# A change to a kernel

A Trainium2 kernel in Tile. Each change is traced through the code before it is run; then its result is given, and at the end why.

## The inputs

From the reference program:

~~~python
D_MODEL = 1024
BATCH = 1
SEQ = 1024
DEPTH = 1
N_HEADS = 16
HEAD_DIM = D_MODEL // N_HEADS
D_ATTN = N_HEADS * HEAD_DIM
BLOCK_Q = 128
SB_SCALE = HEAD_DIM ** -0.5
POOL_WINDOWS = (2, 4, 8, 16)
N_POOL_GROUPS = len(POOL_WINDOWS)
D_POOL = D_MODEL
POOL_GROUP_DIM = D_POOL // N_POOL_GROUPS
SPLITS = (D_ATTN, D_ATTN, D_ATTN, D_ATTN, D_POOL, D_POOL, D_MODEL, D_MODEL)
IN_COLS = sum(SPLITS)
EPS = 1e-6
kernel_name = "hybrid_stickbreak_pool_block"
_drawn_inputs = setup_inputs
def setup_inputs(seed: int = 0) -> dict:
    key = jax.random.key(seed)
    ks = jax.random.split(key, 13)
    f32 = jnp.float32
    nrm = lambda k, shape, s: jax.random.normal(k, shape, f32) * s
    return {
        "x": nrm(ks[0], (BATCH, SEQ, D_MODEL), 1.0),
        "c": nrm(ks[1], (BATCH, D_MODEL), 1.0),
        "norm_gain": 1.0 + nrm(ks[2], (DEPTH, D_MODEL), 0.05),
        "w_ada": nrm(ks[3], (DEPTH, D_MODEL, 3 * D_MODEL), 0.5 * D_MODEL ** -0.5),
        "b_ada": nrm(ks[4], (DEPTH, 3 * D_MODEL), 0.01),
        "w_in": nrm(ks[5], (DEPTH, D_MODEL, IN_COLS), D_MODEL ** -0.5),
        "pool_w": nrm(ks[6], (DEPTH, N_POOL_GROUPS, POOL_GROUP_DIM, POOL_GROUP_DIM), POOL_GROUP_DIM ** -0.5),
        "pool_scale": 1.0 + nrm(ks[7], (DEPTH, D_POOL), 0.1),
        "w_branch_a": nrm(ks[8], (DEPTH, D_ATTN, D_MODEL), D_ATTN ** -0.5),
        "w_branch_b": nrm(ks[9], (DEPTH, D_POOL, D_MODEL), D_POOL ** -0.5),
        "w_out": nrm(ks[10], (DEPTH, D_MODEL, D_MODEL), D_MODEL ** -0.5),
        "final_gain": 1.0 + nrm(ks[11], (D_MODEL,), 0.05),
    }
def setup_inputs(seed=0):
    import zlib
    import numpy as np
    out = dict(_drawn_inputs(seed))
    spreads = {}
    factors = {'norm_gain': 5.294, 'b_ada': 8.0, 'pool_scale': 5.329}
    for name, (base, spread) in spreads.items():
        noise = np.random.default_rng([zlib.crc32(name.encode()), seed]).standard_normal(out[name].shape)
        drawn = base * np.exp(spread * noise) if base else spread * noise
        out[name] = __import__('jax').numpy.asarray(drawn.astype(out[name].dtype))
    for name, factor in factors.items():
        out[name] = (out[name] * factor).astype(out[name].dtype)
    return out
~~~

## The kernel

This version passes the check below.

~~~python
from contextlib import ExitStack
from itertools import cycle
import concourse.bass as bass
import concourse.tile as tile
from concourse import mybir
from concourse._compat import with_exitstack
from concourse.masks import make_identity
F32 = mybir.dt.float32
F32R = mybir.dt.float32r
AF = mybir.ActivationFunctionType
ALU = mybir.AluOpType
PSUM = bass.MemoryType.PSUM
P = 128
D = 1024
S = 1024
KB = D // P
NP = 8
QUANTA = (70,) * 8
GATES = (0, 1, 2, 1, 2, 1, 1, 2)
HT_ORDER = ((0, 0), (0, 2), (1, 0), (1, 2), (0, 1), (0, 3), (1, 1), (1, 3))
LEAD = {0: 3, 1: 3, 2: 3, 3: 3}
NBE = (4, 4)
SHARE = (7,) * 8
DEPTH = 2
FIRST = (32, 30)
Z_TAGS = ("z",)
BANKS = {"pj": 2, "z": 2, "av": 2, "tr": 2}
NWT = 4
PLAIN = 8
LO_V = (1, 1, 1, 1, 1, 1, 1, 0)
LO_PB = (1, 1, 1, 1, 1, 1, 2, 2)
DIFFS = {1: 0, 4: 1, 7: 2, 10: 3}
HD = 64
LOAD_WO = (0, 0, 0, 1, 1, 2, 2, 2)
WHOLE, G2 = 2, 1
BUSY = 10
EPS = 1e-6
WINDOWS = (2, 4, 8, 16)
CQ, CK, CV, CZA, CU, CZB, CMA, CMB = (8 * i for i in range(8))
@with_exitstack
def block_kernel(ctx, tc, a, out):
    nc = tc.nc
    v, act, gp = nc.vector, nc.scalar, nc.gpsimd
    def pool(name, **kw):
        return tc.tile_pool(name=name, bufs=1, reuse_waits="tile", **kw)
    const = ctx.enter_context(pool("const"))
    big = ctx.enter_context(pool("big"))
    wts = ctx.enter_context(pool("wts"))
    dram = ctx.enter_context(tc.tile_pool(name="dram", bufs=1, space=bass.MemoryType.DRAM))
    psp = ctx.enter_context(tc.tile_pool(name="psp", bufs=2, space=PSUM))
    def bank(tag, name):
        return psp.tile([P, 512], F32, tag=tag, bufs=BANKS[tag], name=name)
    ga_d = dram.tile([NP, P, S], F32, name="ga_d")
    sa_d = dram.tile([KB, P, S], F32, name="sa_d")
    g_d = dram.tile([1, D], F32, name="g_d")
    v_d = dram.tile([NP, P, 8, 4 * HD], F32, name="v_d")
    sb_d = dram.tile([KB, P, S], F32, name="sb_d")
    pb_d = dram.tile([KB, P, S], F32, name="pb_d")
    u_d = dram.tile([KB, P, S], F32, name="u_d")
    wl_d = dram.tile([5 * KB, P, D], F32, name="wl_d")
    ident = const.tile([P, P], F32, name="ident")
    make_identity(nc, ident)
    ones = const.tile([P, P], F32, name="ones")
    gp.memset(ones, 1.0)
    mhalf = const.tile([P, 8], F32, name="mhalf")
    gp.memset(mhalf, -0.5)
    vecs = const.tile([P, 40], F32, name="vecs")
    nc.sync.dma_start(vecs, a["vecs"])
    c_v, gain_v, psc_v = vecs[:, 0:8], vecs[:, 8:16], vecs[:, 16:24]
    bada_v = vecs[:, 24:40]
    pinned = [False]
    def order(op):
        def issue(*args, **kw):
            ins = op(*args, **kw)
            if pinned[0]:
                tc.keep_in_program_order(ins)
        return issue
    mm = order(nc.tensor.matmul)
    def transpose(dst, src):
        order(nc.tensor.transpose)(dst, src, ident)
    def split(src, shape, pl, tag, bufs, hi_eng, lo_eng, name):
        hl = pl.tile([shape[0], 2] + list(shape[1:]), F32R, tag=tag, bufs=bufs, name=name)
        hi, lo = hl[:, 0], hl[:, 1]
        copy_to(hi_eng, hi, src)
        lo_eng.tensor_tensor(lo, src, hi.bitcast(F32), op=ALU.subtract)
        return hi, lo
    def copy_to(eng, dst, src):
        if eng is act:
            act.copy(dst, src)
        elif eng is gp:
            gp.tensor_scalar(dst, src, 1.0, 0.0, op0=ALU.mult, op1=ALU.add)
        else:
            v.tensor_copy(dst, src)
    def load_w(src, name, hi_eng, lo_eng):
        raw = wts.tile([P, KB, P], F32, tag="raw", bufs=2, name=name + "_raw")
        nc.sync.dma_start(raw.rearrange("p k c -> p (k c)"), src)
        return split(raw, [P, KB, P], wts, "whl", 2, hi_eng, lo_eng, name)
    tiles = []
    gates = [c + j for j in range(KB) for c in (CMA, CMB)]
    for p in range(NP):
        tiles += [CK + p, CQ + p] + [gates.pop(0) for _ in range(GATES[p])] + [CZA + p]
    tiles += gates
    early_lo = iter(range(PLAIN, len(tiles)))
    def make_lo(pl, n, tag=None):
        for _ in range(n):
            i = next(early_lo)
            if tag:
                raw, hi = (pl.tile([P, D], t_, tag=tag, bufs=5, name=f"l{i}_{n_}") for n_, t_ in (("raw", F32), ("hi", F32R)))
            else:
                raw = pl.tile([P, D], F32, tag="lraw", bufs=3, name=f"l{i}_raw")
                hi = pl.tile([P, D], F32R, tag="lhi", bufs=1, name=f"l{i}_hi")
            nc.sync.dma_start(raw, a["w_in"][tiles[i]])
            act.copy(hi, raw)
            v.tensor_sub(raw.bitcast(F32R), raw, hi.bitcast(F32))
            nc.sync.dma_start(wl_d[i], raw)
    def load_parts(i, name):
        if i < PLAIN:
            return load_w(a["w_in"][tiles[i]], name, act, gp)
        raw = wts.tile([P, KB, P], F32, tag="raw", bufs=2, name=name + "_raw")
        nc.sync.dma_start(raw.rearrange("p k c -> p (k c)"), a["w_in"][tiles[i]])
        hl = wts.tile([P, 2, KB, P], F32R, tag="whl", bufs=2, name=name)
        nc.sync.dma_start(hl[:, 1].rearrange("p k c -> p (k c)").bitcast(F32), wl_d[i])
        act.copy(hl[:, 0], raw)
        return hl[:, 0], hl[:, 1]
    def mm3(ps, whl, mhl, kbs, mov, first=True, last=True):
        (wh, wl), (mh, ml) = whl, mhl
        n = len(kbs)
        for i, kb in enumerate(kbs):
            for j, (w, m) in enumerate(((wh, mh), (wh, ml), (wl, mh))):
                mm(
                    ps, w[:, kb], mov(m, kb),
                    start=first and i == 0 and j == 0, stop=last and i == n - 1 and j == 2,
                )
    hT = big.tile([P, 2, KB, S], F32R, tag="hm", bufs=1, name="hT")
    h_hi, h_lo = hT[:, 0], hT[:, 1]
    def hmov(sh):
        return lambda m, kb: m[:, kb, sh * 512:sh * 512 + 512]
    def project(ct, name, use, he, le):
        whl = load_w(a["w_in"][ct], name, he, le)
        for sh in range(2):
            ps = bank("pj", f"{name}_{sh}")
            mm3(ps, whl, (h_hi, h_lo), range(KB), hmov(sh))
            use(sh, ps)
    def sigmoid_out(pl, bufs, dst, name):
        def use(sh, ps):
            sg = pl.tile([P, 512], F32, tag="sg", bufs=bufs, name=f"{name}_sg{sh}")
            tc.keep_in_program_order(act.activation(sg, ps, AF.Sigmoid))
            act.dma_start(dst[:, sh * 512:sh * 512 + 512], sg)
        return use
    def copy_out(pl, bufs, dst, name):
        def use(sh, ps):
            sg = pl.tile([P, 512], F32, tag="sg", bufs=bufs, name=f"{name}_sg{sh}")
            act.copy(sg, ps)
            act.dma_start(dst[:, sh * 512:sh * 512 + 512], sg)
        return use
    early = ExitStack()
    first = early.enter_context(pool("first", side="right"))
    with pool("init") as init:
        sig = const.tile([P, 8], F32, name="csig")
        act.activation(sig, c_v, AF.Sigmoid)
        sc = const.tile([P, 8], F32, name="csilu")
        v.tensor_mul(sc, c_v, sig)
        affb = const.tile([P, 8], F32, name="affb")
        v.scalar_tensor_tensor(affb, bada_v[:, 8:16], 1.0, gain_v, ALU.add, ALU.mult)
        crow = init.tile([P, D], F32, tag="vjunk", bufs=1, name="crow")[0:1]
        nc.sync.dma_start(crow, a["c_row"])
        scb = init.tile([P, D], F32, name="scb")
        idle = bank("av", "idle")
        for _ in range(BUSY):
            mm(idle[:, :P], ones, ident, start=True, stop=True)
        def spread():
            crows = [bank("tr", f"crow{hf}") for hf in range(2)]
            for hf in range(2):
                mm(crows[hf], ones[0:1, :], crow[:, hf * 512:hf * 512 + 512], start=True, stop=True)
            for hf in range(2):
                sigb = init.tile([P, 512], F32, tag="hf", bufs=2, name=f"sigb{hf}")
                order(act.activation)(sigb, crows[hf], AF.Sigmoid)
                order(v.tensor_mul)(scb[:, hf * 512:hf * 512 + 512], crows[hf], sigb)
        mods = init.tile([P, KB, 2], F32, name="mods")
        mod = [mods[:, kb] for kb in range(KB)]
        xe = [init.tile([P, D + 1], F32, name=f"x{sb}") for sb in range(4)]
        for x_ in xe:
            gp.memset(x_[:, D:], (EPS * D) ** 0.5)
        xs = [x_[:, :D] for x_ in xe]
        def load(dst, src):
            tc.keep_in_program_order(nc.sync.dma_start(dst, src))
        def load_x(sb):
            if sb in (4, 6):
                pr = init.tile([P, 2, D], F32, tag="wa", bufs=3, name=f"x{sb}")
                xs.extend([pr[:, 0], pr[:, 1]])
            load(xs[sb], a["x"][sb * P:(sb + 1) * P, :])
        stats = {}
        def square_x(sb):
            st = stats[sb] = init.tile([P, 4], F32, tag="st", bufs=4, name=f"st{sb}")
            junk = init.tile([P, D + 1], F32, tag="junk", bufs=1, name=f"junk{sb}")[:, :D + (sb < 4)]
            order(act.activation)(junk, xs[sb] if sb > 3 else xe[sb], AF.Square, scale=D ** -0.5, accum_out=st[:, 0:1])
            if sb > 3:
                gp.tensor_scalar(st[:, 0:1], st[:, 0:1], 1.0, EPS, op0=ALU.mult, op1=ALU.add)
            gp.tensor_tensor(st[:, 2:3], st[:, 0:1], mhalf[:, 0:1], op=ALU.pow)
        def scale_x(sb, cl=slice(0, D)):
            order(v.tensor_scalar_mul)(xs[sb][:, cl], xs[sb][:, cl], stats[sb][:, 2:3])
        was = {}
        def load_mod(kb, parts=(slice(0, 2),)):
            if kb not in was:
                was[kb] = init.tile([P, 2, D], F32, tag="wa", bufs=3, name=f"wa{kb}")
            for i in parts:
                load(was[kb][:, i].rearrange("p k c -> p (k c)"), a["w_mod"][kb][:, i.start * D:i.stop * D])
        accs_m = {}
        def modulation(kb, parts_=(0, 1)):
            wa = was[kb]
            if kb not in accs_m:
                accs_m[kb] = init.tile([P, 2], F32, tag="acc", bufs=2, name=f"acc{kb}")
            acc = accs_m[kb]
            for i in parts_:
                vj = init.tile([P, D], F32, tag="vjunk", bufs=1, name=f"mj{kb}_{i}")
                order(v.scalar_tensor_tensor)(vj, wa[:, i], 1.0, scb, ALU.mult, ALU.mult, accum_out=acc[:, i:i + 1])
                if kb == 0 and i == 0:
                    order(v.tensor_add)(mod[0][:, 0:1], acc[:, 0:1], bada_v[:, 0:1])
                elif kb == 0:
                    order(v.scalar_tensor_tensor)(mod[0][:, 1:2], acc[:, 1:2], gain_v[:, 0:1], affb[:, 0:1], ALU.mult, ALU.add)
                elif i == 0:
                    order(act.activation)(mod[kb][:, 0:1], acc[:, 0:1], AF.Identity, bias=bada_v[:, kb:kb + 1])
                else:
                    order(act.activation)(mod[kb][:, 1:2], acc[:, 1:2], AF.Identity, bias=affb[:, kb:kb + 1], scale=gain_v[:, kb:kb + 1])
            if parts_[-1] == 1:
                del was[kb]
        xts = {}
        def turn_x(sh, kb):
            pt = xts[sh, kb] = bank(("tr", "av")[kb % 2], f"xt{sh}_{kb}")
            for i in range(4):
                transpose(pt[:, i * P:(i + 1) * P], xs[4 * sh + i][:, kb * P:(kb + 1) * P])
        def make_h(sh, kb, lo_eng):
            hf = init.tile([P, 512], F32, tag="hf", bufs=2, name=f"hf{sh}_{kb}")
            order(act.activation)(hf, xts.pop((sh, kb)), AF.Identity, bias=mod[kb][:, 0:1], scale=mod[kb][:, 1:2])
            sl = slice(sh * 512, sh * 512 + 512)
            order(act.copy)(h_hi[:, kb, sl], hf)
            lows[kb] = hf
            if lo_eng:
                low_h(sh, kb, lo_eng)
        lows = {}
        def low_h(sh, kb, lo_eng):
            hf, sl = lows.pop(kb), slice(sh * 512, sh * 512 + 512)
            order(lo_eng.tensor_sub)(h_lo[:, kb, sl], hf, h_hi[:, kb, sl].bitcast(F32))
        NA = 6
        tags = ("pj", "pj", "z", "z", "av", "tr")
        wg, maps, halves = {}, {}, {}
        def load_map(g):
            maps[g] = init.tile([P, 2, 256], F32, tag="praw", bufs=2, name=f"praw{g}")
            load(maps[g], a["pool_w"][g].rearrange("(k p) d -> p k d", p=P))
        def load_half(g, hf, raw=None):
            if raw is None:
                raw = wts.tile([P, D], F32, tag="raw", bufs=2, name=f"wt{g}_{hf}_raw")
            load(raw, a["w_ut"][g, hf])
            halves[g, hf] = raw.rearrange("p (c k) -> p c k", c=2)
        def split_map(g):
            hl = init.tile([P, 2, 2, 256], F32R, tag="phl", bufs=1, name=f"phl{g}")
            order(act.copy)(hl[:, 0], maps[g])
            order(v.tensor_sub)(hl[:, 1], maps[g], hl[:, 0].bitcast(F32))
            maps[g] = hl
        def split_half(g, hf):
            raw = halves[g, hf]
            hl = halves[g, hf] = wts.tile([P, 2, 2, 512], F32R, tag="whl", bufs=2, name=f"wt{g}_{hf}")
            order(act.copy)(hl[:, 0], raw)
            order(v.tensor_sub)(hl[:, 1], raw, hl[:, 0].bitcast(F32))
        def mapped(g, q, tag):
            if g not in wg:
                wg[g] = first.tile([P, 2, KB, 256], F32R, tag="wg", bufs=4, name=f"wg{g}")
            ps = bank(tag, f"wm{g}_{q}")
            th, ml = halves[g, q // 2], maps[g]
            for e in range(2):
                ks = slice((2 * q + e) % 4 * P, (2 * q + e) % 4 * P + P)
                pairs = [(th[:, cb, ks], ml[:, cb]) for cb in range(2)] if g < WHOLE else [
                    (th[:, i, cb, ks], ml[:, j, cb]) for i, j in ((0, 0), (0, 1), (1, 0)) for cb in range(2)]
                for n, (l, r) in enumerate(pairs):
                    mm(ps[:, e * 256:e * 256 + 256], l, r, start=n == 0, stop=n == len(pairs) - 1)
            def out(which=(0, 1)):
                dst = wg[g][:, :, 2 * q:2 * q + 2].rearrange("p i k d -> p i (k d)")
                if 0 in which:
                    order(act.copy)(dst[:, 0], ps)
                if 1 in which:
                    order(v.tensor_sub)(dst[:, 1], ps, dst[:, 0].bitcast(F32))
            return out
        def parts(i):
            sl = slice(i % 2 * P, i % 2 * P + P)
            return wg[i // 2][:, 0, :, sl], wg[i // 2][:, 1, :, sl]
        use = [copy_out(first, 2, u_d[i], f"u{i}") for i in range(KB)]
        load_half(0, 0)
        load_map(0)
        load_half(0, 1)
        load_x(0)
        load_map(1)
        t1 = wts.tile([P, 2, KB * P], F32, tag="whl", bufs=2, name="wt1")
        load_half(1, 0, t1[:, 0])
        load_x(1)
        load_mod(0, [slice(0, 1)])
        load_x(2)
        load_mod(0, [slice(1, 2)])
        load_x(3)
        load_half(1, 1, t1[:, 1])
        load_mod(1)
        load_mod(2)
        pinned[0] = True
        hi, lo_ = (0,), (1,)
        m00 = mapped(0, 0, "pj")
        square_x(0)
        m00(hi)
        m00(lo_)
        m01 = mapped(0, 1, "pj")
        m01(hi)
        spread()
        scale_x(0)
        m01(lo_)
        m02 = mapped(0, 2, "z")
        square_x(1)
        m02()
        scale_x(1)
        m03 = mapped(0, 3, "z")
        modulation(0, (0,))
        m03()
        square_x(2)
        m10 = mapped(1, 0, "pj")
        m10(hi)
        m11 = mapped(1, 1, "pj")
        modulation(0, (1,))
        load_mod(3)
        load_map(2)
        for hf in range(2):
            load_half(2, hf)
        square_x(3)
        scale_x(2, slice(0, P))
        m10(lo_)
        m11(hi)
        scale_x(3, slice(0, P))
        m11(lo_)
        turn_x(0, 0)
        m12 = mapped(1, 2, "av")
        scale_x(2, slice(P, D))
        scale_x(3, slice(P, D))
        make_h(0, 0, None)
        m13 = mapped(1, 3, "tr")
        turn_x(0, 1)
        m12(hi)
        modulation(1)
        load_mod(4)
        low_h(0, 0, v)
        m13(hi)
        m12(lo_)
        make_h(0, 1, None)
        m13(lo_)
        whl = {i: parts(i) for i in range(4)}
        accs = [bank(tags[i], f"ua{i}") for i in range(4)]
        h = (h_hi, h_lo)
        sl = slice(0, 512)
        def cast(g, hf):
            raw = halves[g, hf]
            hl = halves[g, hf] = wts.tile([P, 2, 2, 512], F32R, tag="whl", bufs=2, name=f"wt{g}_{hf}")
            order(act.copy)(hl[:, 0], raw)
            return lambda: order(v.tensor_sub)(hl[:, 1], raw, hl[:, 0].bitcast(F32))
        def cast_map(g):
            raw = maps[g]
            hl = maps[g] = init.tile([P, 2, 2, 256], F32R, tag="phl", bufs=1, name=f"phl{g}")
            order(act.copy)(hl[:, 0], raw)
            return lambda: order(v.tensor_sub)(hl[:, 1], raw, hl[:, 0].bitcast(F32))
        def modulate(kb):
            modulation(kb)
            if kb + 3 < KB:
                load_mod(kb + 3)
        pend = {}
        for kb in range(KB):
            new = kb == 4
            if new:
                for i in (4, 5):
                    whl[i] = parts(i)
                    accs.append(bank(tags[i], f"ua{i}"))
            todo = [(i, k) for i in range(len(accs)) for k in range(0 if i > 3 and new else kb, kb + 1)]
            for n, (i, k) in enumerate(todo):
                mm(accs[i], whl[i][0][:, k], h_hi[:, k, sl], start=k == 0, stop=False)
                mm(accs[i], whl[i][1][:, k], h_hi[:, k, sl], start=False, stop=False)
            if kb + 2 < KB:
                turn_x(0, kb + 2)
            if kb == 2:
                pend["map"]()
                pend["a"]()
                low_h(0, 3, v)
                pend["b"] = cast(2, 1)
                m20, m21 = (mapped(2, q, ("av", "tr")[q]) for q in (0, 1))
                m20(hi)
                modulate(4)
                pend["b"]()
                m20(lo_)
                m21(hi)
                m21(lo_)
            elif kb + 2 < KB:
                modulate(kb + 2)
            if kb + 1 < KB and kb != 2:
                low_h(0, kb + 1, v)
            for i, k in todo:
                mm(accs[i], whl[i][0][:, k], h_lo[:, k, sl], start=False, stop=k == KB - 1)
            if kb == 1:
                pend["map"] = cast_map(2)
            if kb + 2 < KB:
                make_h(0, kb + 2, None)
            if kb == 1:
                pend["a"] = cast(2, 0)
            if kb == 3:
                m22, m23 = (mapped(2, q, ("av", "tr")[q % 2]) for q in (2, 3))
                m22()
                m23()
                load_map(3)
                for hf in range(2):
                    load_half(3, hf)
            if kb == KB - 2:
                for sb in range(4, 8):
                    load_x(sb)
                split_map(3)
                for hf in range(2):
                    split_half(3, hf)
                for sb in range(4, 8):
                    square_x(sb)
                    scale_x(sb)
        for q in range(4):
            mapped(3, q, ("av", "tr")[q % 2])()
        for i in (6, 7):
            whl[i] = parts(i)
        pinned[0] = False
        for i in range(NA):
            use[i](0, accs[i])
        for i in range(NA, KB):
            ps = bank("pj", f"u{i}_0")
            mm3(ps, whl[i], h, range(KB), hmov(0))
            use[i](0, ps)
        for kb in range(KB):
            turn_x(1, kb)
            make_h(1, kb, v)
    invn = const.tile([P, 16], F32, name="invn")
    for j in range(16):
        gp.memset(invn[:, j:j + 1], 1.0 / (16 - j))
    dhls = {}
    def make_d(j):
        win = WINDOWS[j // 2]
        u = dif.tile([P, S + 16], F32, tag="u", bufs=2, name=f"u{j}")
        v.memset(u[:, S:], 0.0)
        nc.sync.dma_start(u[:, :S], u_d[j])
        cur, n, step = u, S + 16, 1
        while step < win:
            nxt = dif.tile([P, S + 16], F32, tag="win", bufs=2, name=f"win{j}_{step}")
            n -= step
            v.tensor_add(nxt[:, :n], cur[:, :n], cur[:, step:step + n])
            cur, step = nxt, 2 * step
        t0 = S - win + 1
        d = dif.tile([P, S], F32, tag="d", bufs=5, name=f"d{j}")
        v.scalar_tensor_tensor(d[:, :t0], cur[:, :t0], 1.0 / win, u[:, :t0], ALU.mult, ALU.subtract)
        tl = dif.tile([P, 16], F32, tag="tl", bufs=2, name=f"tl{j}")
        v.tensor_mul(tl[:, :win - 1], cur[:, t0:S], invn[:, 16 - win + 1:])
        v.tensor_sub(d[:, t0:], tl[:, :win - 1], u[:, t0:S])
        dhls[j] = d
    with pool("vp") as vp:
        def load_wv(hf, k2):
            raw = wts.tile([P, 2, 512], F32, tag="raw", bufs=2, name=f"wv{hf}_{k2}_raw")
            nc.sync.dma_start(raw.rearrange("p k c -> p (k c)"), a["w_v"][hf, k2])
            return split(raw, [P, 2, 512], vp, "wv", 6, act, v, f"wv{hf}_{k2}")
        wv = [[load_wv(0, k2) for k2 in range(4)]]
        for i in reversed(range(KB)):
            ps = bank("pj", f"u{i}_1")
            mm3(ps, whl[i], h, range(KB), hmov(1))
            use[i](1, ps)
            make_lo(vp, 1)
        early.close()
        diffs = ExitStack()
        dif = diffs.enter_context(pool("dif", side="right"))
        for hf in range(2):
            if hf == 0:
                wv.append([load_wv(1, k2) for k2 in range(4)])
            for sb in range(8):
                ss = slice(sb * P, (sb + 1) * P)
                ps = bank("pj", f"v{sb}_{hf}")
                for kb in range(KB):
                    hh, hl = h_hi[:, kb, ss], h_lo[:, kb, ss]
                    wh, wl = (w[:, kb % 2] for w in wv[hf][kb // 2])
                    for n, (l, w) in enumerate(((hh, wh), (hh, wl), (hl, wh))):
                        mm(ps, l, w, start=kb == 0 and n == 0, stop=kb == KB - 1 and n == 2)
                vo = dif.tile([P, 8, 2, HD], F32R, tag="vo", bufs=3, name=f"vo{sb}_{hf}")
                pv = ps.rearrange("p (h d) -> p h d", d=HD)
                act.copy(vo[:, :, 0], pv)
                v.tensor_sub(vo[:, :, 1], pv, vo[:, :, 0].bitcast(F32))
                nc.sync.dma_start(
                    v_d[4 * hf:4 * hf + 4, :, sb].rearrange("n p c -> p n c"),
                    vo.rearrange("p (n h) i d -> p n (h i d)", h=2).bitcast(F32),
                )
                make_lo(vp, LO_V[sb])
                if 8 * hf + sb in DIFFS:
                    make_d(DIFFS[8 * hf + sb])
    with pool("pb") as pb:
        gb = pb.tile([P, 2, KB, S], F32R, name="gb")
        for j in range(KB):
            if j not in dhls:
                make_d(j)
            zs = [pb.tile([P, 512], F32, tag="zs", bufs=3, name=f"zs{j}_{sh}") for sh in range(2)]
            def silu(sh, ps):
                z, sl = zs[sh], slice(sh * 512, sh * 512 + 512)
                act.activation(z, ps, AF.Sigmoid)
                v.tensor_mul(z, ps, z)
                v.scalar_tensor_tensor(z, dhls[j][:, sl], psc_v[:, j:j + 1], z, ALU.mult, ALU.mult)
                act.copy(gb[:, 0, j, sl], z)
                v.tensor_sub(gb[:, 1, j, sl], z, gb[:, 0, j, sl].bitcast(F32))
            project(CZB + j, f"wzb{j}", silu, act, v)
            del dhls[j]
        gacc, bg = (dif.tile([P, S + 16], F32, tag="u", bufs=2, name=n)[:, :D] for n in ("gacc", "bg"))
        nc.sync.dma_start(bg, a["b_gate"].broadcast_to([P, D]))
        for j in range(KB):
            sm = [pb.tile([P, 512], F32, tag="zs", bufs=3, name=f"sm{j}_{sh}") for sh in range(2)]
            whl = load_w(a["w_branch_b"][j], f"wb{j}", v, gp)
            wg = wts.tile([P, D], F32, tag="raw", bufs=2, name=f"wg{j}")
            nc.sync.dma_start(wg, a["w_gate"][j * P:(j + 1) * P, :])
            if j == 0:
                v.tensor_scalar_mul(gacc, wg, sc[:, 0:1])
            else:
                v.scalar_tensor_tensor(gacc, wg, sc[:, j:j + 1], gacc, ALU.mult, ALU.add)
            for sh in range(2):
                ps = bank("pj", f"pb{j}_{sh}")
                mm3(ps, whl, (gb[:, 0], gb[:, 1]), range(KB), hmov(sh))
                act.copy(sm[sh], ps)
                nc.sync.dma_start(pb_d[j][:, sh * 512:sh * 512 + 512], sm[sh])
            make_lo(dif, LO_PB[j], "d")
        for hf in range(2):
            sl = slice(hf * 512, hf * 512 + 512)
            ps = bank("z", f"gate{hf}")
            mm(ps, ones, gacc[:, sl], start=True, stop=True)
            v.tensor_add(bg[:, sl], ps, bg[:, sl])
        nc.sync.dma_start(g_d, bg[0:1, :])
    diffs.close()
    logits = ExitStack()
    atz = logits.enter_context(pool("atz", side="right"))
    with pool("at") as at:
        pair = {}
        klz = [atz.tile([P, 2, S], F32R, name=f"kl{i}") for i in range(2)]
        for t_ in klz:
            for h in range(2):
                gp.memset(t_[64 * (1 - h):64 * (1 - h) + 64, h].bitcast(F32), 0.0)
        def pair_tiles(p, use):
            def tile_(tag, shape, dt=F32R, pl=atz):
                return pl.tile([P] + shape, dt, tag=tag, bufs=2, name=f"{tag}_{p}")
            if use is use_k:
                pair[p] = dict(kh=tile_("kh", [2, S]), kl=klz[p % 2])
            elif use is use_q:
                pair[p]["q"] = [tile_(f"q{h}", [S]) for h in range(2)]
            elif use is use_za:
                pair[p].update(vv=tile_("vv", [8, 2, 2, HD], pl=at), za=tile_("za", [S], F32, at))
        def half(h):
            return slice(64 * h, 64 * h + 64)
        def use_q(p, sh, ps):
            qs, sl = pair[p]["q"], slice(sh * 512, sh * 512 + 512)
            for h in range(2):
                r, o = half(h), half(1 - h)
                act.copy(qs[h][r, sl], ps[r])
                v.tensor_sub(qs[h][o, sl], ps[r], qs[h][r, sl].bitcast(F32))
        def use_k(p, sh, ps):
            kh, kl, sl = pair[p]["kh"], pair[p]["kl"], slice(sh * 512, sh * 512 + 512)
            for h in range(2):
                r, o = half(h), half(1 - h)
                act.copy(kh[r, h, sl], ps[r])
                v.tensor_sub(kl[r, h, sl], ps[r], kh[r, h, sl].bitcast(F32))
                act.dma_start(kh[o, h, sl].bitcast(F32), kh[r, h, sl].bitcast(F32))
        def load_v(p):
            nc.sync.dma_start(pair[p]["vv"].rearrange("p b h i d -> p (b h i d)").bitcast(F32), v_d[p].rearrange("p b c -> p (b c)"))
        def use_za(p, sh, ps):
            z = pair[p]["za"][:, sh * 512:sh * 512 + 512]
            act.activation(z, ps, AF.Sigmoid)
            v.tensor_mul(z, ps, z)
        def projections():
            todo = []
            gates = [(c + j, j, d_) for j in range(KB) for c, d_ in ((CMA, sa_d), (CMB, sb_d))]
            for p in range(NP):
                todo += [(CK + p, p, use_k), (CQ + p, p, use_q)]
                todo += [gates.pop(0) for _ in range(GATES[p])]
                todo.append((CZA + p, p, use_za))
            todo += gates
            ws = {}
            def load(i):
                if i < len(todo) and i not in ws:
                    ct = todo[i][0]
                    assert ct == tiles[i]
                    ws[i] = load_parts(i, f"w{ct}_{i}")
            for i, (ct, p, use) in enumerate(todo):
                load(i)
                load(i + 1)
                pair_tiles(p, use)
                if use is use_za:
                    load_v(p)
                gate = use not in (use_k, use_q, use_za)
                if gate:
                    out_ = sigmoid_out(at, 3, use[p], f"m{ct}")
                for sh in range(2):
                    ps = bank("pj", f"p{ct}_{sh}")
                    for kb in range(KB):
                        wh, wl = ws[i]
                        for n, (w, m) in enumerate(((wh, h_hi), (wh, h_lo), (wl, h_hi))):
                            mm(ps, w[:, kb], m[:, kb, sh * 512:sh * 512 + 512], start=kb == 0 and n == 0, stop=kb == KB - 1 and n == 2)
                        if kb < KB - 1:
                            yield (ct, sh, kb)
                    if gate:
                        out_(sh, ps)
                    else:
                        use(p, sh, ps)
                    yield (ct, sh, KB - 1)
                del ws[i]
        def load_ga(sh, ps):
            ga = []
            for p in ps:
                r_ = fing.tile([P, 512], F32, tag="gr", bufs=3, name=f"gr{sh}_{p}")
                ins = (act if sh == 0 else nc.sync).dma_start(r_, ga_d[p][:, sh * 512:sh * 512 + 512])
                if sh == 1:
                    tc.keep_in_program_order(ins)
                g_ = fing.tile([P, 2, 512], F32R, tag="ga", bufs=12, name=f"ga{sh}_{p}")
                act.copy(g_[:, 0], r_)
                v.tensor_sub(g_[:, 1], r_, g_[:, 0].bitcast(F32))
                ga.append(g_)
            return ga
        unit_rows = {}
        z_tags = cycle(Z_TAGS)
        def z_items(u):
            p, h, t = u
            st = pair[p]
            rows = unit_rows[u] = []
            for qb in (2 * t, 2 * t + 1):
                n0 = qb * P
                W = S - n0
                om = atz.tile([P, S], F32, tag="om", bufs=2, name=f"om{p}_{h}_{qb}")
                g = t // 2
                be = at.tile([P, S - 512 * g], F32, tag=f"be{g}", bufs=NBE[g], name=f"be{p}_{h}_{qb}")
                nch = (W + 511) // 512
                b0 = 0
                for i in range(nch):
                    n = -(-((W - b0) // P) // (nch - i)) * P
                    zp = bank(next(z_tags), f"z{p}_{h}_{qb}_{i}")
                    ks, qsl = slice(n0 + b0, n0 + b0 + n), slice(n0, n0 + P)
                    mm(zp[:, :n], st["q"][h][:, qsl], st["kh"][:, h, ks], start=True, stop=False)
                    mm(zp[:, :n], st["q"][h][:, qsl], st["kl"][:, h, ks], start=False, stop=True)
                    act.activation(om[:, b0:b0 + n], zp[:, :n], AF.Sigmoid, scale=-0.125)
                    act.activation(be[:, b0:b0 + n], zp[:, :n], AF.Sigmoid, scale=0.125)
                    b0 += n
                    if i == 0:
                        for tl, fill in ((om, 1.0), (be, 0.0)):
                            gp.affine_select(out=tl[:, :P], in_=tl[:, :P], pattern=[[1, P]], compare_op=ALU.is_gt, fill=fill, base=0, channel_multiplier=-1)
                    if i == nch - 1:
                        v.tensor_tensor_scan(om[:, :W], om[:, :W], om[:, :W], 1.0, ALU.mult, ALU.min)
                        v.tensor_mul(be[:, 1:W], be[:, 1:W], om[:, :W - 1])
                        rows.append(be)
                    yield
        def turn(u, kp):
            p, h, t = u
            rows, k0 = unit_rows[u], 2 * t
            pt = bank("tr", f"wt{p}_{h}_{t}_{kp}")
            blocks, off = [], 0
            for kb in (2 * kp, 2 * kp + 1):
                qn = min(2, kb - k0 + 1)
                for i in range(qn):
                    col = (kb - k0 - i) * P
                    transpose(pt[:, off + i * P:off + (i + 1) * P], rows[i][:, col:col + P])
                blocks.append((kb, off, qn * P))
                off += qn * P
            wt = at.tile([P, 2, 512], F32R, tag="wt", bufs=NWT, name=f"wt{p}_{h}_{t}_{kp}")
            act.copy(wt[:, 0, :off], pt[:, :off])
            v.tensor_sub(wt[:, 1, :off], pt[:, :off], wt[:, 0, :off].bitcast(F32))
            return wt, blocks if kp > t else blocks[::-1]
        def product(u, kp, wt, blocks):
            p, h, t = u
            vv = pair[p]["vv"]
            if kp == t:
                avs[u] = bank("av", f"av{p}_{h}_{t}").rearrange("p (a q) -> p a q", a=2)
            for j, (kb, o, n) in enumerate(blocks):
                mm(
                    avs[u][:, :, :n], vv[:, kb, h].rearrange("p a d -> p (a d)"), wt[:, :, o:o + n],
                    start=kp == t and j == 0, stop=kp == 3 and j == 1,
                )
        def finish(u):
            p, h, t = u
            del unit_rows[u]
            av, r = avs.pop(u), half(h)
            if h == 0:
                both[t] = at.tile([P, 256], F32, tag="tp", bufs=3, name=f"tp{p}_{t}")
            tp = both[t]
            act.copy(tp[r], av[64:128, 0])
            for i in range(2):
                v.tensor_add(tp[r], av[0:64, i], tp[r])
            if h == 1:
                sl = slice(t * 256, t * 256 + 256)
                gp.tensor_mul(tp, tp, pair[p]["za"][:, sl])
                nc.sync.dma_start(ga_d[p][:, sl], tp)
            if (h, t) == HT_ORDER[-1]:
                del pair[p]
        avs = {}
        both = {}
        units = [(p, h, t) for p in range(NP) for h, t in HT_ORDER]
        ahead = {}
        for i, u in enumerate(units):
            ahead.setdefault(i - LEAD[u[2]], []).append(u)
        proj = projections()
        def fill(n):
            for _ in range(n):
                if next(proj, None) is None:
                    return
        def n_z(u):
            return 4 if u[2] < 2 else 2
        chunks = [(u, kp) for u in units for kp in range(u[2], 4)]
        turned_ = []
        def turn_next():
            c = len(turned_)
            if c < len(chunks):
                turned_.append(turn(*chunks[c]))
        def av_items(u):
            c = chunks.index((u, u[2]))
            for kp in range(u[2], 4):
                turn_next()
                yield
                product(u, kp, *turned_[c])
                turned_[c] = None
                c += 1
                if kp == 3:
                    finish(u)
                yield
        def first_items():
            for _ in range(DEPTH):
                turn_next()
                yield
        def step(zus, i, quanta):
            gens = [(z_items(zu), n_z(zu)) for zu in zus]
            if i == -1:
                gens.append((first_items(), DEPTH))
            if i >= 0:
                gens.append((av_items(units[i]), 2 * (4 - units[i][2])))
            order = sorted(((k + 0.5) / n, j) for j, (g, n) in enumerate(gens) for k in range(n))
            done = 0
            for k, (_, j) in enumerate(order):
                next(gens[j][0])
                upto = quanta * (k + 1) // len(order)
                fill(upto - done)
                done = upto
            for g, _ in gens:
                assert next(g, None) is None
        fill(FIRST[0])
        pinned[0] = True
        early_ = sorted(s_ for s_ in ahead if s_ < 0)
        for n, s_ in enumerate(early_):
            step(ahead[s_], s_, FIRST[1] * (n + 1) // len(early_) - FIRST[1] * n // len(early_))
        for p in range(NP):
            used = 0
            for k in range(8):
                upto = QUANTA[p] * sum(SHARE[:k + 1]) // sum(SHARE)
                step(ahead.get(p * 8 + k, []), p * 8 + k, upto - used)
                used = upto
                if p * 8 + k == max(ahead):
                    logits.close()
                    fing = ctx.enter_context(pool("fing", side="right"))
                    ga = load_ga(0, range(NP - 1))
        pinned[0] = False
        ga += load_ga(0, [NP - 1])
        fill(10000)
    with pool("fin") as fin:
        def load_wo(kb):
            wr = fin.tile([P, D], F32, tag="wor", bufs=2, name=f"wor{kb}")
            nc.sync.dma_start(wr, a["w_out"][kb * P:(kb + 1) * P, :])
            tc.keep_in_program_order(act.copy(wo[:, 0, kb], wr))
            v.tensor_sub(wo[:, 1, kb], wr, wo[:, 0, kb].bitcast(F32))
        bg = fin.tile([P, D], F32, name="bg")
        nc.sync.dma_start(bg, g_d.broadcast_to([P, D]))
        fg = fin.tile([P, D], F32, name="fg")
        nc.sync.dma_start(fg, a["final_gain"].broadcast_to([P, D]))
        wo = big.tile([P, 2, KB, D], F32R, tag="hm", bufs=1, name="wo")
        wo_blocks = iter(range(KB))
        for sh in range(2):
            sl = slice(sh * 512, sh * 512 + 512)
            ms = []
            for j in range(KB):
                whl = load_w(a["w_branch_a"][j], f"wa{sh}_{j}", act, v)
                s_ = fin.tile([P, 512], F32, tag="s_", bufs=2, name=f"s{sh}_{j}")
                nc.sync.dma_start(s_, sa_d[j][:, sl])
                m_ = fin.tile([P, 512], F32, tag="m_", bufs=2, name=f"m{sh}_{j}")
                nc.sync.dma_start(m_, sb_d[j][:, sl])
                b_ = fin.tile([P, 512], F32, tag="b_", bufs=2, name=f"b{sh}_{j}")
                nc.sync.dma_start(b_, pb_d[j][:, sl])
                v.tensor_mul(m_, m_, b_)
                ps = bank("pj", f"pa{sh}_{j}")
                n = 0
                for p in range(NP):
                    for w, m in ((whl[0], ga[p][:, 0]), (whl[0], ga[p][:, 1]), (whl[1], ga[p][:, 0])):
                        mm(ps, w[:, p], m, start=n == 0, stop=n == 23)
                        n += 1
                v.tensor_mul(s_, ps, s_)
                v.tensor_add(m_, m_, s_)
                ms.append(split(m_, [P, 512], fin, "mhl", 8, v, v, f"mhl{sh}_{j}"))
                if sh == 0:
                    for _ in range(LOAD_WO[j]):
                        load_wo(next(wo_blocks))
            if sh == 0:
                ga = load_ga(1, range(NP))
            for i in range(4):
                sb = 4 * sh + i
                ss = slice(i * P, (i + 1) * P)
                y = fin.tile([P, D], F32, tag="y", bufs=2, name=f"y{sb}")
                nc.sync.dma_start(y, a["x"][sb * P:(sb + 1) * P, :])
                q = fin.tile([P, 8], F32, tag="qq", bufs=2, name=f"qq{sb}")
                edges = (0, 512, 896, 1024) if sb == 7 else (0, 512, 1024)
                pieces = [slice(b0, b1) for b0, b1 in zip(edges, edges[1:])]
                for c_, cl in enumerate(pieces):
                    w_ = cl.stop - cl.start
                    ps = bank(("z", "tr")[c_ % 2], f"o{sb}_{c_}")[:, :w_]
                    n = 0
                    for kb in range(KB):
                        mh, ml = ms[kb][0][:, ss], ms[kb][1][:, ss]
                        for l, w in ((mh, wo[:, 0, kb, cl]), (mh, wo[:, 1, kb, cl]), (ml, wo[:, 0, kb, cl])):
                            mm(ps, l, w, start=n == 0, stop=n == 23)
                            n += 1
                    t_ = fin.tile([P, 512], F32, tag="t_", bufs=2, name=f"t{sb}_{c_}")[:, :w_]
                    v.tensor_mul(t_, ps, bg[:, cl])
                    v.tensor_add(y[:, cl], y[:, cl], t_)
                    if sb == 7 and c_ > 0:
                        v.scalar_tensor_tensor(t_, y[:, cl], 1.0, y[:, cl], ALU.mult, ALU.mult, accum_out=q[:, c_:c_ + 1])
                    else:
                        act.activation(t_, y[:, cl], AF.Square, accum_out=q[:, c_:c_ + 1])
                    if c_ == 0:
                        gp.tensor_scalar(q[:, 3:4], q[:, 0:1], 1.0 / D, EPS, op0=ALU.mult, op1=ALU.add)
                    else:
                        v.scalar_tensor_tensor(q[:, 3 + c_:4 + c_], q[:, c_:c_ + 1], 1.0 / D, q[:, 2 + c_:3 + c_], ALU.mult, ALU.add)
                    if sb == 7:
                        (gp if c_ == 0 else v).tensor_mul(y[:, cl], y[:, cl], fg[:, cl])
                gp.tensor_tensor(q[:, 7:8], q[:, 2 + len(pieces):3 + len(pieces)], mhalf[:, 0:1], op=ALU.pow)
                for hf in range(2):
                    cl = slice(hf * 512, hf * 512 + 512)
                    o_ = out[sb * P:(sb + 1) * P, cl]
                    if sb < 7:
                        v.scalar_tensor_tensor(y[:, cl], y[:, cl], q[:, 7:8], fg[:, cl], ALU.mult, ALU.mult)
                        nc.sync.dma_start(o_, y[:, cl])
                    elif hf == 0:
                        act.mul(y[:, cl], y[:, cl], q[:, 7:8])
                        act.dma_start(o_, y[:, cl])
                    else:
                        v.tensor_scalar_mul(y[:, cl], y[:, cl], q[:, 7:8])
                        nc.sync.dma_start(o_, y[:, cl])
def kernel(x, c, norm_gain, w_ada, b_ada, w_in, pool_w, pool_scale,
           w_branch_a, w_branch_b, w_out, final_gain):
    import numpy as np
    import concourse.bacc as bacc
    from concourse.bass_utils import run_bass_kernel_spmd
    def cols(t):
        return np.asarray(t).reshape(-1, P).T
    def col_tiles(w):
        w = np.asarray(w)
        k, n = w.shape
        t = w.reshape(k // P, P, n // P, P).transpose(2, 1, 0, 3)
        return np.ascontiguousarray(t).reshape(n // P, P, k)
    b = np.asarray(b_ada)[0]
    wm = np.asarray(w_ada)[0]
    w_mod = wm[:, :2 * D].reshape(D, 2, KB, P).transpose(2, 3, 1, 0)
    b_mod = cols(b[:2 * D])
    w_v = np.asarray(w_in)[0][:, 2 * D:3 * D].reshape(4, 2, P, 2, 512).transpose(3, 0, 2, 1, 4)
    w_ut = np.asarray(w_in)[0][:, CU * P:CU * P + D].reshape(2, 512, 4, 2, P).transpose(2, 0, 4, 3, 1)
    arrays = {
        "x": np.ascontiguousarray(np.asarray(x)[0, ::-1]),
        "vecs": np.ascontiguousarray(np.concatenate(
            [cols(np.asarray(c)[0]), cols(np.asarray(norm_gain)[0]), cols(np.asarray(pool_scale)[0]), b_mod], axis=1)),
        "c_row": np.ascontiguousarray(np.asarray(c)[0][None]),
        "b_gate": np.ascontiguousarray(b[2 * D:][None]),
        "final_gain": np.ascontiguousarray(np.asarray(final_gain)[None]),
        "w_mod": np.ascontiguousarray(w_mod).reshape(KB, P, 2 * D),
        "w_gate": np.ascontiguousarray(wm[:, 2 * D:]),
        "w_in": col_tiles(np.asarray(w_in)[0]),
        "w_ut": np.ascontiguousarray(w_ut).reshape(4, 2, P, D),
        "w_v": np.ascontiguousarray(w_v).reshape(2, 4, P, D),
        "pool_w": np.ascontiguousarray(np.asarray(pool_w)[0]),
        "w_branch_a": col_tiles(np.asarray(w_branch_a)[0]),
        "w_branch_b": col_tiles(np.asarray(w_branch_b)[0]),
        "w_out": np.ascontiguousarray(np.asarray(w_out)[0]),
    }
    nc = bacc.Bacc("TRN2", target_bir_lowering=False, num_devices=1, dynamic_dma_scratch_size=2048)
    aps = {k: nc.dram_tensor(f"in_{k}", t.shape, F32, kind="ExternalInput").ap() for k, t in arrays.items()}
    out = nc.dram_tensor("out_y", (S, D), F32, kind="ExternalOutput").ap()
    with tile.TileContext(nc, schedule_with_timeline_sim=True) as tc:
        block_kernel(tc, aps, out)
    r = run_bass_kernel_spmd(nc, [{f"in_{k}": t for k, t in arrays.items()}], core_ids=[0])
    y = np.asarray(r.results[0]["out_y"])
    return np.ascontiguousarray(y[::-1])[None]
~~~

## The check

Each version is built for the chip and then run in the instruction-level simulator with its race detector on. The run must end, and the outputs must be finite and agree with the reference within bounds. A version can fail by a data race, a semaphore race, a deadlock, NaN or inf, wrong values, a read of memory that it has not written, or a refusal by the build. The simulator fills memory that was never written with NaN and refuses most reads of bytes that still belong to an earlier tile. Tile gives a tile its slot at its first write; tiles of one tag take their slots in the order in which the code first writes them, while other ready work may be reordered; a deadlock over slots is found when the kernel is built.

## Change 1, to the kernel above

~~~diff
--- before.py
+++ after.py
@@ -357,58 +357,76 @@
             order(act.copy)(hl[:, 0], raw)
             return lambda: order(v.tensor_sub)(hl[:, 1], raw, hl[:, 0].bitcast(F32))
         def cast_map(g):
-            raw = maps[g]
-            hl = maps[g] = init.tile([P, 2, 2, 256], F32R, tag="phl", bufs=1, name=f"phl{g}")
-            order(act.copy)(hl[:, 0], raw)
-            return lambda: order(v.tensor_sub)(hl[:, 1], raw, hl[:, 0].bitcast(F32))
-        def modulate(kb):
-            modulation(kb)
-            if kb + 3 < KB:
-                load_mod(kb + 3)
-        pend = {}
+            raws[g] = maps[g]
+            maps[g] = init.tile([P, 2, 2, 256], F32R, tag="phl", bufs=1, name=f"phl{g}")
+            order(act.copy)(maps[g][:, 0], raws[g])
+        def low_map(g):
+            order(v.tensor_sub)(maps[g][:, 1], raws.pop(g), maps[g][:, 0].bitcast(F32))
+        raws = {}
+        def hi_products(todo):
+            for i, k in todo:
+                mm(accs[i], whl[i][0][:, k], h_hi[:, k, sl], start=k == 0, stop=False)
+                mm(accs[i], whl[i][1][:, k], h_hi[:, k, sl], start=False, stop=False)
+        def lo_products(todo):
+            for i, k in todo:
+                mm(accs[i], whl[i][0][:, k], h_lo[:, k, sl], start=False, stop=k == KB - 1)
         for kb in range(KB):
-            new = kb == 4
-            if new:
+            todo = [(i, kb) for i in range(len(accs))]
+            hi_products(todo)
+            if kb == 4:
+                m22 = mapped(2, 2, "av")
+                m22()
                 for i in (4, 5):
                     whl[i] = parts(i)
                     accs.append(bank(tags[i], f"ua{i}"))
-            todo = [(i, k) for i in range(len(accs)) for k in range(0 if i > 3 and new else kb, kb + 1)]
-            for n, (i, k) in enumerate(todo):
-                mm(accs[i], whl[i][0][:, k], h_hi[:, k, sl], start=k == 0, stop=False)
-                mm(accs[i], whl[i][1][:, k], h_hi[:, k, sl], start=False, stop=False)
+                late = [(i, k) for i in (4, 5) for k in range(5)]
+                hi_products(late)
+                todo += late
             if kb + 2 < KB:
                 turn_x(0, kb + 2)
-            if kb == 2:
-                pend["map"]()
-                pend["a"]()
+            if kb == 0:
+                modulation(2, (0,))
+                cast_map(2)
+                modulation(2, (1,))
+                low_h(0, 1, v)
+            elif kb == 1:
+                modulation(3, (0,))
+                t2a_lo = cast(2, 0)
+                modulation(3, (1,))
+                low_h(0, 2, v)
+            elif kb == 2:
+                low_map(2)
+                t2a_lo()
+                t2b_lo = cast(2, 1)
+                modulation(4)
                 low_h(0, 3, v)
-                pend["b"] = cast(2, 1)
-                m20, m21 = (mapped(2, q, ("av", "tr")[q]) for q in (0, 1))
-                m20(hi)
-                modulate(4)
-                pend["b"]()
-                m20(lo_)
-                m21(hi)
-                m21(lo_)
+                t2b_lo()
+            elif kb == 3:
+                m20 = mapped(2, 0, "av")
+                modulation(5, (0,))
+                m20()
+                modulation(5, (1,))
             elif kb + 2 < KB:
-                modulate(kb + 2)
-            if kb + 1 < KB and kb != 2:
+                modulation(kb + 2)
+            if kb + 5 < KB:
+                load_mod(kb + 5)
+            if 3 < kb and kb + 1 < KB:
                 low_h(0, kb + 1, v)
-            for i, k in todo:
-                mm(accs[i], whl[i][0][:, k], h_lo[:, k, sl], start=False, stop=k == KB - 1)
-            if kb == 1:
-                pend["map"] = cast_map(2)
-            if kb + 2 < KB:
-                make_h(0, kb + 2, None)
-            if kb == 1:
-                pend["a"] = cast(2, 0)
+            if kb == 4:
+                m23 = mapped(2, 3, "tr")
+                m23(hi)
+            lo_products(todo)
             if kb == 3:
-                m22, m23 = (mapped(2, q, ("av", "tr")[q % 2]) for q in (2, 3))
-                m22()
-                m23()
+                m21 = mapped(2, 1, "tr")
+                m21()
+                low_h(0, 4, v)
                 load_map(3)
                 for hf in range(2):
                     load_half(3, hf)
+            if kb + 2 < KB:
+                make_h(0, kb + 2, None)
+            if kb == 4:
+                m23(lo_)
             if kb == KB - 2:
                 for sb in range(4, 8):
                     load_x(sb)
~~~

### Trace

**Step 1. The diff, hunk by hunk.**
- `cast_map` now stores the raw map in `raws[g]`; its subtraction moves to `low_map`. It touches `praw` and `phl`.
- `modulate` and `pend` go; `load_mod(kb + 5)` is called in the loop. This touches tag `wa`, 3 slots.
- `hi_products` and `lo_products` wrap the accumulating matmuls into `ua0..ua5`.
- At `kb == 4`, `m22` uses an `av` bank, then `ua4` (`av`) and `ua5` (`tr`) are taken, and `late` runs k = 0..4 for them.
- kb 0..3: modulations are divided, and casts, lows and `m20` (`av`) are placed anew.
- At `kb == 4`, `m23` (`tr`) and `m23(hi)` stand before `lo_products`; `m23(lo_)` stands after `make_h`.
- At `kb == 3`, `m21` (`tr`), `low_h(0, 4, v)` and the loads for map 3 follow `lo_products`.

**Step 2. Names and the raw map.** Does `low_map` find its data? `raws = {}` is executed before the loop. `cast_map(2)` at kb 0 fills `raws[2]`, and `low_map(2)` at kb 2 pops it. `praw2` stays in its slot until that subtraction. `praw3` is the fourth `praw` tile of two slots and takes that of `praw1`, last read by `mapped(1, 3)`. `phl2` is complete before `m20` at kb 3.

**Step 3. `wa` slots and divided modulation.** The loads run as follows: wa5 at kb 0 after modulation 2, wa6 at kb 1 after modulation 3, wa7 at kb 2 after modulation 4. Each needs one of three slots, freed by wa2, wa3 and wa4. `modulation(2, (0,))` leaves `was[2]` in place because `parts_[-1] == 1` is false; the second call deletes it. `accs_m` keeps one `acc` tile across both calls, and both calls stand ahead of `make_h(0, kb)`, so both columns are written before mod[kb] is used.

**Step 4. Weight halves of group 2.** `cast(2, 0)` at kb 1 takes the second `whl` slot. `cast(2, 1)` at kb 2 needs that of `wt1`, whose last readers are the group 1 products before the loop. Both low parts are written at kb 2 by `t2a_lo()` and `t2b_lo()`. `m20` and `m21` read half 0, `m22` and `m23` half 1, all from kb 3 on. `load_half(3, hf)` reuses `raw` slots only after kb 2 has read them.

**Step 5. `hf` slots and h_lo.** Lows are issued thus: h_lo[1] at kb 0, [2] at kb 1, [3] at kb 2, [4] at kb 3 after `lo_products`, [5] at kb 4. `lo_products` at kb 3 reads only k = 3. At kb 4 it reads k = 4 and, for `late`, k = 0..4, all written by then. `make_h(0, 5)` needs the slot of `hf0_3`, released at kb 2. `make_h(0, 6)` needs that of `hf0_4`, released at kb 3. No wait points forward here.

**Step 6. Does `late` read only finished weights?** `mapped(2, q)` writes kb rows 2q and 2q+1 of `wg2`. `late` reads rows 0..4, so it needs q = 0, 1, 2. `m20()` and `m21()` ran at kb 3, and `m22()` is called before `hi_products(late)`. Rows 6 and 7 come from `m23` and are first wanted at kb 6. The values are sound as far as order reaches.

**Step 7. `start` flags of the accumulators.** Each `ua` bank is a group alone, with `start=k == 0` on its first matmul only. The second of each pair has `start=False`. For `ua4` and `ua5`, k = 0 comes first in `late`. At kb 5..7, `todo` spans `len(accs)` = 6, so k = 5, 6, 7 follow and `stop` falls at 7.

**Step 8. The `av` banks, two slots.** kb 1: xt0_3. kb 3: xt0_5, then m20, which takes the slot of xt0_3, read by `make_h(0, 3)` at the end of kb 1. kb 4: m22 comes after m20 was evacuated and after `make_h(0, 5)`. Next comes `ua4`, which takes the other slot. kb 5: xt0_7 takes m22's slot, already evacuated. The `av` tag never wants a third slot.

**Step 9. The `tr` banks, two slots (`"tr": 2`).** kb 0: xt0_2. kb 2: xt0_4. kb 3: m21, after `make_h(0, 2)` released xt0_2, and m21 is evacuated at once by `m21()`. kb 4 in code order:
- `accs.append(bank(tags[5], "ua5"))`, with `tags[5]` = "tr", first written in `hi_products(late)`. It is held until `use[5](0, accs[5])` after the loop. Live: 1.
- `turn_x(0, 6)`: `("tr", "av")[6 % 2]` is "tr", so xt0_6 is written by the four transposes. Its sole reader is the Identity activation in `make_h(0, 6)`. Live: 2.
- `m23 = mapped(2, 3, "tr")`: its matmuls make the first write of a third `tr` tile.

Can m23 obtain a slot? `ua5` still awaits k = 5..7 of the loop, so only xt0_6 can go, and that takes `make_h(0, 6)`.

**Step 10. Can `make_h(0, 6)` run ahead of `m23(hi)`?** The code reads:
`m23 = mapped(2, 3, "tr")` / `m23(hi)` / `lo_products(todo)` ... `make_h(0, kb + 2, None)`.
`m23(hi)` issues `order(act.copy)(dst[:, 0], ps)`, and `make_h` issues `order(act.activation)(hf, xts.pop(...), ...)`. Both are on ScalarE. `pinned[0]` is True from before the loop until `pinned[0] = False` after it, so `order` passes both to `tc.keep_in_program_order`. The activation therefore stays behind the copy. The copy waits for m23's matmuls, the matmuls wait for xt0_6's bank, and that bank waits for the activation. The circle closes.

Could m23 be written before xt0_6 instead? Tiles of a tag are first written in code order, and transposes and matmuls are pinned too. That exit is shut. Taking `ua5`'s bank is no exit either, since its remaining matmuls lie behind m23 on TensorE.

Before the change, m23 was evacuated at kb 3, before `ua5` was taken, so only `ua5` and xt0_6 shared the tag at kb 4.

**Step 11. The remaining places.** The group 3 products after the loop use `av` and `tr` with `ua4` and `ua5` live. One slot of each tag is left, and every product is evacuated directly. The `raw` and `whl` use at kb 6 is unchanged. No new operand breaks an engine rule: PSUM is read only by ScalarE and VectorE, and VectorE takes one PSUM input.

**Step 12. Weighing.** The one fault found is the third live `tr` tile at kb 4, with its release pinned behind its own consumer on ScalarE. It does not depend on timing, and it would be met while slots are assigned, before any value is computed. The forecast is a deadlock over slots found at the build.

Verdict before the run: it deadlocks (chance of passing: 3 in 100).

### Result

The version deadlocked.

~~~text
DeadlockException: Deadlock detected!
Tile wv0_0_raw_873 (needed by I-874, InstDMACopy from kernel.py::478) is waiting for a slot of tag 'raw' of pool 'wts' (bufs=2); all of that tag's slots are held by wt3_0_raw_438, wt3_1_raw_440.
Tile wm2_3_503 (needed by I-504, InstMatmult from kernel.py::74) is waiting for a slot of tag 'tr' of pool 'psp' (bufs=2); all of that tag's slots are held by ua5_469, xt0_6_490.
If the tiles on a line above must be live at the same time, raise bufs= for their tag or give some of them another tag.
  line 896, in kernel: with tile.TileContext(nc, schedule_with_timeline_sim=True) as tc:
~~~

## Trying a fix

Steps 9 and 10 found this fault: `wm2_3_503`, first written by I-504, needs a `tr` slot while `ua5_469` and `xt0_6_490` hold both, and the pinned release of `xt0_6` lies behind it. The `raw` line follows from the jam. `av` has room once `m22` is evacuated.

~~~diff
--- before.py
+++ after.py
@@ -414,5 +414,5 @@
                 low_h(0, kb + 1, v)
             if kb == 4:
-                m23 = mapped(2, 3, "tr")
+                m23 = mapped(2, 3, "av")
                 m23(hi)
             lo_products(todo)
~~~

At kb 4 only `ua4` then holds an `av` bank for long, and `m22()` has already evacuated the other, so m23 takes that one; `tr` keeps just `ua5` and xt0_6. The new risk is xt0_7 at kb 5, which now waits for `m23(lo_)`, issued earlier at the end of kb 4. Bank totals stay the same, and `raw`, `whl` and `phl` free as before. A fault hidden behind the deadlock remains possible. Chance of passing: 90 in 100.

The patched version passed the check.

The run confirms that with m23 in `av` the build finds slots for every tile and the check passes; the patched version was not run on a chip. The patch cures the fault and keeps the change's early `m23(hi)` and late `m23(lo_)`. It gives up a little freedom: xt0_7's transposes now wait for `m23(lo_)` where m22's bank was already evacuated. The code shows no other place to mend.

## Why change 1 failed

The rule that decides the case: tiles of one tag are first written in code order, and a new one waits for a slot until an earlier tile's last use. The check states the order of first writes; `order` with `pinned[0]` True supplies the fixed order on TensorE and ScalarE. Before the change the code evacuated m23 ahead of the first write of `ua5`, so the release of m23's bank waited for neither `ua5` nor xt0_6.

On a chip. The build stops while the instructions are being ordered, so no program exists and nothing reaches a chip.

The trace in hindsight. The forecast was right, and by the real cause: step 9 counted the live tiles and step 10 closed the circle. Step 1 overstates one thing: it has the modulations of kb 0..3 divided, but `modulation(4)` at kb 2 is a single whole call; nothing in the forecast rests on it. Step 8's count for `av` also explains why the patch has room: the code evacuates m22 ahead of m23 and of `xt0_7`. The message's line on tag `raw` was not forecast, but it follows from the same stop: the copies that read `wt3_0_raw` and `wt3_1_raw` at kb 6 are pinned behind `m23(hi)` on ScalarE. The patched version keeps the lines that steps 2 to 7 examine, and it passed the check.

To carry over. When a tile's first write is moved, list the live tiles of its tag at that point and find the instruction that releases each one. If all slots are held and every release must wait, through pinned order or through data, for the new tile's first write or for a later use of it, the build deadlocks. Here xt0_6's release is itself pinned behind `m23(hi)`, while `ua5`'s needs matmuls that are pinned behind m23's.
